# A change to a kernel

A Trainium2 kernel in Tile. Each change is traced through the code before it is run; then its result is given, and at the end why.

## The inputs

From the reference program:

~~~python
D_MODEL = 1024
BATCH = 1
SEQ = 256
DEPTH = 2
HEAD_DIM = 64
BRANCH_WIDTH = D_MODEL
N_BRANCH = 3
SSM_INNER = BRANCH_WIDTH
SSM_HEAD_DIM = 64
SSM_HEADS = SSM_INNER // SSM_HEAD_DIM
SSM_GROUPS = 4
SSM_HEADS_PER_GROUP = SSM_HEADS // SSM_GROUPS
SSM_STATE = 128
SSM_CONV_DIM = SSM_INNER + 2 * SSM_GROUPS * SSM_STATE
CONV_WIDTH = 4
SSD_CHUNK = 128
SWA_HEADS = BRANCH_WIDTH // HEAD_DIM
SWA_KV_HEADS = 4
SWA_GROUP = SWA_HEADS // SWA_KV_HEADS
SWA_WINDOW = 128
SWA_BLOCK = 128
FOX_HEADS = BRANCH_WIDTH // HEAD_DIM
FOX_BLOCK = 128
ROPE_THETA = 10000.0
NORM_EPS = 1e-6
IN_SIZES = (SSM_CONV_DIM, SSM_INNER, SSM_HEADS,
            SWA_HEADS * HEAD_DIM, SWA_KV_HEADS * HEAD_DIM, SWA_KV_HEADS * HEAD_DIM, BRANCH_WIDTH,
            FOX_HEADS * HEAD_DIM, FOX_HEADS * HEAD_DIM, FOX_HEADS * HEAD_DIM, FOX_HEADS, BRANCH_WIDTH,
            N_BRANCH * D_MODEL)
N_IN = sum(IN_SIZES)
DEPTH_2 = 1
MEM_LEN = 256
SSM_WIDTH = 512
SSM_GROUP = 16
SSM_STATE_2 = 64
def setup_inputs(seed=0):
    out = dict(first_inputs(seed))
    for name, value in second_inputs(seed + 1).items():
        if name != "x":
            out[name + "_2"] = value
    return out
def setup_inputs(seed=0):
    import zlib
    import numpy as np
    out = dict(_drawn_inputs(seed))
    spreads = {}
    factors = {'sinks': 3.731,
     'g_mem_2': 8.0,
     'lam_re_2': 64.0,
     'log_dt_2': 173.504,
     'c_im_2': 28.816,
     'g_q_2': 26.126,
     'g_k_2': 35.378,
     'g_qm_2': 6.594,
     'g_km_2': 7.961,
     'b_group_2': 52.976,
     'b_expert_2': 36.951,
     'lam_im_2': 8.0,
     'b_re_2': 8.0,
     'b_im_2': 8.0,
     'c_re_2': 8.0,
     'w_glu_2': 4.385,
     'g_ffn_2': 6.909}
    for name, (base, spread) in spreads.items():
        noise = np.random.default_rng([zlib.crc32(name.encode()), seed]).standard_normal(out[name].shape)
        drawn = base * np.exp(spread * noise) if base else spread * noise
        out[name] = __import__('jax').numpy.asarray(drawn.astype(out[name].dtype))
    for name, factor in factors.items():
        out[name] = (out[name] * factor).astype(out[name].dtype)
    return out
~~~

## The kernel

This version passes the check below. Parts that the changes do not touch are left out, as marked.

~~~python
import math
from contextlib import ExitStack, contextmanager
import numpy as np
import concourse.bass as bass
import concourse.tile as tile
from concourse import mybir
from concourse._compat import with_exitstack
import concourse._compat as _compat
def _warn_once_fixed(msg, *args, **kwargs):
    kwargs.pop("level", None)
_compat.warn_once_per_call_stack = _warn_once_fixed
_compat.log.warn_once_per_call_stack = _warn_once_fixed
# ... lines 13 to 25 left out
RAWX, RAWE = 4, 2
# ... lines 27 to 41 left out
def host_consts():
# ... lines 43 to 56 left out
    inv = np.float32(10000.0) ** (-np.arange(0, 64, 2, dtype=np.float32) / np.float32(64))
    ang = (pos[:, None] * inv[None, :]).astype(np.float32)
    c["rope"] = np.stack([np.cos(ang), np.sin(ang)]).astype(np.float32)
    inv2 = (1.0 / (np.float32(10000.0) ** (np.arange(0, 64, 2, dtype=np.float32) / np.float32(64)))).astype(np.float32)
    c["inv"] = inv2[None, :]
# ... lines 62 to 74 left out
    OFF2[_n] = _o
    _o += _s
# ... lines 77 to 93 stand in the diff
"""
TWO_PI = 6.283185
def bcast_rows(ap, n, p=128):
    return bass.AP(tensor=ap.tensor, offset=ap.offset, ap=[[0, p], [1, n]])
@with_exitstack
def tile_model(ctx: ExitStack, tc: tile.TileContext, I: dict, out: bass.AP):
    nc = tc.nc
    V, S, G, T = nc.vector, nc.scalar, nc.gpsimd, nc.tensor
    const = ctx.enter_context(tc.tile_pool(name="const", bufs=1))
# ... lines 103 to 109 stand in the diff
    lay = phase.enter_context(ExitStack())
    lc = lay.enter_context(tc.tile_pool(name="lc", bufs=1))
    common = {"th", "P", "PT", "cva", "cvt", "rstd", "rstd3", "ss", "nm", "es", "lsum"}
    def wtile(shape, dt, name, bufs=2):
        return (scope[0] if name in common else scope[-1]).tile(shape, dt, name=name, bufs=bufs)
    @contextmanager
    def scoped(name):
        with tc.tile_pool(name=name, bufs=2) as p:
            scope.append(p)
            yield
            scope.pop()
    def mm(o, l, r, start, stop):
        T.matmul(o, l, r, start=start, stop=stop)
# ... lines 123 to 125 left out
    with tc.high_priority(100000):
        nc.sync.dma_start(x[:, 0], I["x"][0, 0:128, :])
        nc.sync.dma_start(row0, bcast_rows(I["norm_w"][0], 1024))
# ... lines 129 to 144 left out
        masks = wtile([128, 3, 128], F32, name="th")
# ... lines 146 to 156 left out
    raws = [lambda: wp.tile([128, 2, 512], F32, name="wraw", bufs=RAW)]
    halves = [(lambda: wp.tile([128, 2, 512], F32R, name="whi", bufs=WHI),
               lambda: wp.tile([128, 2, 512], F32R, name="wlo", bufs=WLO))]
    wcount, scount, share, knob = [0], [0], [SH1], [0]
# ... lines 161 to 173 left out
    def wsplit(raw, n):
        scount[0] += 1
        hi, lo = (f() for f in halves[scount[0] % len(halves)])
# ... lines 177 to 180 left out
    def packed(ps, raw, xT):
        hi, lo = (w.rearrange("p a (b n) -> p (a b) n", b=4) for w in wsplit(raw, 512))
# ... lines 183 to 187 left out
    def proj_tok(xT, src, c0, n, evict, KT=8):
        hv = wload(src, c0, n, KT)
        ps = [psum.tile([128, 512], F32, name="proj", bufs=3) for _ in range(2)]
        for i, (hi, lo) in enumerate(hv):
# ... lines 192 to 202 left out
    def proj_fm(xT, src, c0, n, evict, KT=8):
        for b0 in range(0, n // 128, 2):
            ps = [psum.tile([128, 512], F32, name="proj", bufs=3) for _ in range(2)]
            for k0 in range(0, KT, 4):
                hi, lo = (w.rearrange("p a (b n) -> p (a b) n", n=256)
                          for w in wpiece4(src, k0, c0 + b0 * 128))
                xh, xl = xT[k0 // 4]
                for b in range(2):
                    cs = slice(b * 128, b * 128 + 128)
# ... lines 212 to 223 left out
    def proj_plain(xf, src, c0, n, evict, KT=8):
        ps = [psum.tile([128, 512], F32, name="proj", bufs=3) for _ in range(2)]
        for k0 in range(0, KT, 2):
# ... lines 227 to 237 left out
    def unit(claim=False, dt=F32):
        u = act.tile([128, 1024], dt, name="u", bufs=16)
        if claim:
            G.memset(u[:, 0:1].bitcast(F32), 0.0)
        return u
# ... lines 243 to 245 left out
        hi, lo = half
        tt = slice(t * 128, t * 128 + 128)
        ps = psum.tile([128, 4, 128], F32, name="tp", bufs=2)
# ... lines 249 to 262 left out
        S.activation(dst, xt, AF.Square, accum_out=ss)
        r = rstd_of(ss, 1, 1024)
        V.scalar_tensor_tensor(dst, xt, r[:, 0:1], w_ap, op0=OP.mult, op1=OP.mult)
    def load_row(ap, n, name="rowb", bufs=1):
        w = (const.tile if name == "rowb" else wtile)([128, n], F32, name=name, bufs=bufs)
        nc.sync.dma_start(w, bcast_rows(ap, n))
        return w
# ... lines 270 to 280 left out
        th = wtile([128, 512], F32, name="th")
        S.activation(th, ps, AF.Tanh, scale=0.5)
        V.scalar_tensor_tensor(th, th, 1.0, ps, op0=OP.add, op1=OP.mult)
# ... lines 284 to 291 left out
    def attn_heads(heads, scores, vsrc, pv, pcol, nS, l_out, sink=None, masks=None):
        nb = nS // 128
        nh = len(heads)
        sc = psum.tile([128, 512], F32, name="sc", bufs=2)
# ... lines 296 to 314 left out
        tp = psum.tile([128, 4, 128], F32, name="tp", bufs=2)
# ... lines 316 to 323 left out
    def head_norm(dst, pv, lsum, f=0.5, nh=8):
# ... lines 325 to 327 left out
    def layer(l):
# ... lines 329 to 356 left out
            dps = psum.tile([128, 512], F32, name="proj", bufs=3)
# ... lines 358 to 379 left out
            tp = psum.tile([128, 4, 128], F32, name="tp", bufs=2)
# ... lines 381 to 388 left out
            cw = wtile([128, 5, 16], F32, name="cw", bufs=1)
# ... lines 390 to 393 left out
            tp = psum.tile([128, 4, 128], F32, name="tp", bufs=2)
# ... lines 395 to 421 left out
            pv = psum.tile([128, 512], F32, name="pv", bufs=1)
# ... lines 423 to 454 left out
                tp = psum.tile([128, 4, 128], F32, name="tp", bufs=2)
# ... lines 456 to 461 left out
        def a_ssd(c, t):
# ... lines 463 to 465 left out
                    ps = psum.tile([128, 512], F32, name="sc", bufs=2)
# ... lines 467 to 471 left out
            pv = psum.tile([128, 512], F32, name="pv", bufs=1)
            nh = 4 // (t + 1)
            for h0 in range(8 * c, 8 * c + 8, nh):
                ps = psum.tile([128, 512], F32, name="sc", bufs=2)
# ... lines 476 to 487 left out
                E = G if knob[0] and (h0 // nh) % knob[0] == knob[0] - 1 else V
# ... lines 489 to 500 left out
            sq = wtile([128, 512], F32, name="th")
# ... lines 502 to 518 left out
        def rope(dst, src, t, nh):
# ... lines 520 to 522 left out
            u = wtile([128, 512], F32, name="th")
            uv = u[:, :nh * 32].rearrange("p (h d) -> p h d", h=nh)
            E = G if knob[0] else V
# ... lines 526 to 531 left out
        def b_rope(t):
# ... lines 533 to 540 left out
            qr = unit()
# ... lines 542 to 546 left out
                tp = psum.tile([128, 4, 128], F32, name="tp", bufs=2)
# ... lines 548 to 550 left out
            tp = psum.tile([128, 4, 128], F32, name="tp", bufs=2)
# ... lines 552 to 560 left out
            pv = psum.tile([128, 512], F32, name="pv", bufs=1)
# ... lines 562 to 575 left out
        def z(i, c):
# ... lines 577 to 581 left out
            proj_tok(xT, W, OFF1["abc"[i] + "z"] + 512 * c, 512, lambda t, ps: mul_silu2(y[:, t], ps))
# ... lines 583 to 586 left out
        def gate(i, c):
            gb = load_row(I["gate_bias"][l, i, 512 * c:512 * c + 512], 512, name="gb", bufs=2)
# ... lines 589 to 592 left out
            proj_tok(xT, W, OFF1["gates"] + 1024 * i + 512 * c, 512, ev_g)
        def pr(i, c):
            if "m" not in Q:
                Q["m"] = merged_tiles()
            cs, gt, first = slice(512 * c, 512 * c + 512), gts[i, c], ("m", c) not in Q
            E = G if knob[0] else V
            Q["m", c] = True
            def ev_p(t, ps):
                m = Q["m"][t][:, cs]
                if first:
                    V.scalar_tensor_tensor(m, gt[:, t], 1.0, ps, op0=OP.add, op1=OP.mult)
                else:
                    V.scalar_tensor_tensor(gt[:, t], gt[:, t], 1.0, ps, op0=OP.add, op1=OP.mult)
# ... lines 606 to 612 stand in the diff
        for t in range(2):
            for c in range(2):
                tsplit(merged[t][:, 512 * c:512 * c + 512], t, pair[c], scale=0.5)
        return pair
    def layer_out(l, pair):
        for c in range(2):
            cs = slice(512 * c, 512 * c + 512)
# ... lines 620 to 632 stand in the diff
        V.tensor_scalar(nn, nn, -MAGIC, None, op0=OP.add)
        c1 = 6.28125
        c2 = float(np.float32(round((2 * math.pi - c1) * 2 ** 21) / 2 ** 21))
        c3 = 2 * math.pi - c1 - c2
# ... lines 637 to 658 stand in the diff
        V.tensor_scalar(ph, p, MAGIC, -MAGIC, op0=OP.add, op1=OP.add)
        V.tensor_sub(p, p, ph)
# ... lines 661 to 667 stand in the diff
        w = unit()
        n = w[:, 0:512]
        av, bv = arg[:, 0:512], w[:, 512:1024]
        full = [128, 2, 16, 16]
        tb = tsm[:, :, None, :].to_broadcast(full)
        def times(dst, src):
            V.tensor_tensor(dst.rearrange("p (k j t) -> p k j t", k=2, j=16), tb,
                            src[:, None, :, None].to_broadcast(full), op=OP.mult)
# ... lines 676 to 679 left out
        times(bv, pl)
        V.tensor_add(av, av, bv)
# ... lines 682 to 697 stand in the diff
        V.scalar_tensor_tensor(dst, t1, -0.693359375, dst, op0=OP.mult, op1=OP.add)
        V.scalar_tensor_tensor(dst, t1, 2.12194440e-4, dst, op0=OP.mult, op1=OP.add)
        V.tensor_scalar(t1, t1, -127.0, 127.0, op0=OP.max, op1=OP.min)
        V.tensor_scalar(t3, t1, 127.0, 8388608.0, op0=OP.add, op1=OP.mult)
        V.tensor_scalar(t2, dst, 1.0 / 5040, None, op0=OP.mult)
        for k in (720, 120, 24, 6, 2, 1):
# ... lines 704 to 718 stand in the diff
        V.reciprocal(dt, dt)
        V.tensor_mul(t1, n_re, lam[:, 0])
        V.tensor_mul(t2, n_im, lam[:, 1])
        V.tensor_add(t1, t1, t2)
        V.tensor_mul(f[:, 0], t1, dt)
        V.tensor_mul(t1, n_im, lam[:, 0])
        V.tensor_mul(t2, n_re, lam[:, 1])
# ... lines 726 to 754 stand in the diff
            bbf = self.bb.rearrange("p i c n -> p (i c n)")
            for a in range(2):
                ps_ = slice(64 * a, 64 * a + 64)
                for c, op in ((0, OP.subtract), (1, OP.add)):
                    base = bbf[ps_, 128 * c + 16 * a:128 * c + 16 * a + 16]
# ... lines 760 to 773 stand in the diff
            for c in range(2):
                T.transpose(tp[:, c, :], z[:, c].rearrange("p a d -> p (a d)"), ident)
# ... lines 776 to 787 stand in the diff
                               ap=[list(base.ap[0]), [stride, 2], [0, 16], [1, 16]])
            tu = unit()
            tw, tx = tu[:, 0:512], tu[:, 512:1024]
            v4 = lambda t: t.rearrange("p (c a b) -> p c a b", c=2, a=16)
            ca, sa = (cs[:, k + 256 + 16 * j:k + 272 + 16 * j][:, None, :, None].to_broadcast(full)
                      for k in (256, 848))
# ... lines 794 to 799 stand in the diff
            for c in range(2):
                mm(bu[:, 256 * c:256 * c + 256], self.bT[q][:, 2 * i + c, :], self.u[:, q, :], True, True)
            w, h = unit(), unit()
            A, B = w[:, 0:512], w[:, 512:1024]
            v2 = lambda t: t.rearrange("p (c s) -> p c s", c=2)
            hr, hi, m = h[:, 0:256], h[:, 256:512], h[:, 512:1024]
            V.tensor_tensor(v2(A), v2(bu), ct, op=OP.mult)
            V.tensor_tensor(v2(B), v2(bu), st, op=OP.mult)
            F.tensor_add(hr, A[:, 0:256], B[:, 256:512])
            F.tensor_sub(hi, A[:, 256:512], B[:, 0:256])
            rb = self.r[:, j:j + 1].to_broadcast([128, 256])
            V.tensor_tensor_scan(m[:, 0:256], rb, hr, 0.0, op0=OP.mult, op1=OP.add)
            V.tensor_tensor_scan(m[:, 256:512], rb, hi, 0.0, op0=OP.mult, op1=OP.add)
            V.tensor_tensor(v2(A), v2(m), ct, op=OP.mult)
            V.tensor_tensor(v2(B), v2(m), st, op=OP.mult)
            o = self.h[q][i // 2][:, 512 * (i % 2):512 * (i % 2) + 512]
            E.tensor_sub(o[:, 0:256], A[:, 0:256], B[:, 256:512])
            E.tensor_add(o[:, 256:512], B[:, 0:256], A[:, 256:512])
        def end(self, q):
# ... lines 819 to 826 stand in the diff
            V.tensor_mul(t, y, y)
            V.tensor_scalar(t, t, 0.044715, 1.0, op0=OP.mult, op1=OP.add)
# ... lines 829 to 831 left out
        def glu(self):
            out_ = unit().rearrange("p (q s) -> p q s", q=4)
            raw = [raw_piece(I["w_glu_2"][0], 0, 512, k0) for k0 in (0, 2)]
            for b0 in (0, 2):
                ps = [psum.tile([128, 512], F32, name="proj", bufs=3) for _ in range(2)]
                for b in range(2):
                    cs = slice(128 * (b0 + b), 128 * (b0 + b) + 128)
                    for K in range(4):
                        mm(ps[b][:, :256], raw[K // 2][:, K % 2, cs], self.u[:, K, :], K == 0, K == 3)
                for b in range(2):
                    th = wtile([128, 256], F32, name="cva")
                    S.activation(th, ps[b][:, :256], AF.Tanh, scale=0.25)
                    V.scalar_tensor_tensor(out_[:, b0 + b, :], th, 1.0, self.u[:, b0 + b, :], op0=OP.add, op1=OP.mult)
            return out_
    def rms_heads(src, nh, hd, grow, dst):
        sq = wtile([128, 512], F32, name="th")
# ... lines 848 to 857 left out
        else:
            S.activation(sq[:, :n], src, AF.Square)
            V.tensor_reduce(ss[:, :nh], sq[:, :n].rearrange("p (h d) -> p h d", h=nh), axis=AX.X, op=OP.add)
            rs = rstd_of(ss[:, :nh], nh, hd)
# ... lines 862 to 868 stand in the diff
        V.tensor_mul(dst[:, :, 0:32], x1, c)
        V.tensor_mul(uv, x2, s)
        V.tensor_sub(dst[:, :, 0:32], dst[:, :, 0:32], uv)
        V.tensor_mul(dst[:, :, 32:64], x2, c)
        V.tensor_mul(uv, x1, s)
        V.tensor_add(dst[:, :, 32:64], dst[:, :, 32:64], uv)
    def unit_row(ap):
        w = unit()
        nc.sync.dma_start(w, bcast_rows(ap, 1024))
# ... lines 878 to 890 left out
    def mem_kv(pair):
        kmT = unit().rearrange("p (j s) -> p j s", j=4)
        vm = unit().rearrange("p (t d) -> p t d", t=2)
        gk = load_row(I["g_km_2"][0], 128, name="gkm", bufs=1)
        def ev(t, ps):
            k = wtile([128, 512], F32, name="P")
            rms_heads(ps, 4, 128, gk, k)
            tp = psum.tile([128, 4, 128], F32, name="tp", bufs=2)
            for j in range(4):
                T.transpose(tp[:, j, :], k[:, j * 128:j * 128 + 128], ident)
            S.copy(kmT[:, :, t * 128:t * 128 + 128], tp)
        proj_tok(pair, I["w_mem_kv_2"][0], 0, 512, ev)
        proj_tok(pair, I["w_mem_kv_2"][0], 512, 512, lambda t, ps: S.copy(vm[:, t], ps))
        return kmT, vm
    def final_norm(wb):
        for t in range(2):
# ... lines 907 to 909 left out
            r = rstd_of(ss, 1, 1024)
# ... lines 911 to 917 stand in the diff
            if pair is not None:
                wf = load_row(I["final_norm_w"], 1024)
# ... lines 920 to 931 stand in the diff
                final_norm(wf)
        def normed():
            nonlocal xT, xf
            xf = [unit().rearrange("p (k s) -> p k s", k=4) for _ in range(2)]
            xT = normT(x, None, wm, xf)
        def memory_kv():
            nonlocal kmT, vm
            kmT, vm = mem_kv(mpair)
        def inputs():
            nonlocal u_fm
            u_fm = unit().rearrange("p (q s) -> p q s", q=4)
            proj_fm(xT, W, OFF2["u"], 512, lambda b, ps: S.copy(u_fm[:, b, :], ps))
            s5.start(u_fm)
        gq = load_row(I["g_q_2"][0], 64, name="gq", bufs=1)
        V.tensor_scalar(gq, gq, 0.125, None, op0=OP.mult)
        gk = load_row(I["g_k_2"][0], 64, name="gk", bufs=1)
        gqm = load_row(I["g_qm_2"][0], 128, name="gqm", bufs=1)
# ... lines 949 to 951 left out
        qr, qT, iT, kT, vk = [], None, None, None, ()
        vd = wtile([128, 2, 64], F32, name="vd", bufs=1)
        wi = wtile([128, 2, 4], F32, name="wi", bufs=1)
        def ev_kv(t, ps):
# ... lines 956 to 977 stand in the diff
            iT = unit().rearrange("p (j s) -> p j s", j=4)
            kT = unit().rearrange("p (j s) -> p j s", j=4)
            G.memset(kT, 0.0)
            proj_tok(xT, W, OFF2["k"], 452, ev_kv)
            for t in range(2):
                tt = slice(t * 128, t * 128 + 128)
                tp = psum.tile([128, 4, 128], F32, name="tp", bufs=2)
                for j in range(4):
                    T.transpose(tp[:, j, :], qr[t][:, 512 + j * 128:640 + j * 128], ident)
                S.copy(iT[:, 0:2, tt], tp[:, 0:2, :])
# ... lines 988 to 990 left out
        def queries():
            nonlocal qT
            qT = unit().rearrange("p (j s) -> p j s", j=4)
            proj_tok(xT, W, OFF2["q"], 512, ev_q)
            for t in range(2):
                tp = psum.tile([128, 4, 128], F32, name="tp", bufs=2)
                for j in range(4):
                    T.transpose(tp[:, j, :], qr[t][:, j * 128:j * 128 + 128], ident)
                S.copy(qT[:, :, t * 128:t * 128 + 128], tp)
        def positions():
            nonlocal vk
# ... lines 1002 to 1004 left out
            pq = wtile([128, 2], mybir.dt.int32, name="pos_i", bufs=1)
# ... lines 1006 to 1017 left out
            vk = kh, kl, valid, isc, qf
# ... lines 1019 to 1024 left out
                ps = psum.tile([128, 512], F32, name="sc", bufs=2)
# ... lines 1026 to 1053 left out
            pv = psum.tile([128, 512], F32, name="pv", bufs=1)
# ... lines 1055 to 1063 left out
        def mem_q():
# ... lines 1065 to 1068 left out
                tp = psum.tile([128, 4, 128], F32, name="tp", bufs=2)
# ... lines 1070 to 1078 left out
            pv = psum.tile([128, 512], F32, name="pv", bufs=1)
# ... lines 1080 to 1087 left out
        def gate(i, c):
            R["gate", i, c] = gt = unit().rearrange("p (t d) -> p t d", t=2)
            (proj_plain if i == 0 else proj_tok)(xf if i == 0 else xT, W, OFF2["gates"] + 1024 * i + 512 * c, 512,
                                                 lambda t, ps: S.activation(gt[:, t], ps, AF.Tanh, scale=0.5))
        def up(i, c):
            name, w = (("ssm", "w_up_ssm_2"), ("dsa", "w_up_dsa_2"), ("mem", "w_up_mem_2"))[i]
            gt = R["gate", i, c]
# ... lines 1095 to 1098 left out
            def ev_p(t, ps):
# ... lines 1100 to 1105 left out
                else:
                    V.scalar_tensor_tensor(gt[:, t], gt[:, t], 1.0, ps, op0=OP.add, op1=OP.mult)
                    (G if i == 1 else V).tensor_add(merged[t][:, cs_], merged[t][:, cs_], gt[:, t])
            (proj_plain if i == 0 else proj_tok)([R[name]], I[w][0], 512 * c, 512, ev_p, KT=4)
        def glu():
            R["ssm"] = s5.glu()
        def ahead(n):
            for _ in range(n):
# ... lines 1114 to 1120 stand in the diff
        merged = R["merged"]
# ... lines 1122 to 1129 left out
    extra, turns, last, fetched, slots, firsts = [], [0], [], [], [], []
    flat = lambda w: w.rearrange("p a n -> p (a n)")
    kinds = dict(w=lambda: flat(wp.tile([128, 2, 512], F32, name="wraw", bufs=RAW)),
                 h=lambda: flat(wp.tile([128, 2, 512], F32, name="whi", bufs=WHI)),
                 l=lambda: flat(wp.tile([128, 2, 512], F32, name="wlo", bufs=WLO)),
# ... lines 1135 to 1141 stand in the diff
        turns[0] += 1
        if n < len(RING):
            w = kinds[RING[n]]()
            slots.append(w)
# ... lines 1146 to 1175 left out
        V.tensor_reduce(mx, v, axis=AX.X, op=OP.max)
# ... lines 1177 to 1179 left out
        V.tensor_reduce(cm, oh, axis=AX.X, op=OP.max)
# ... lines 1181 to 1199 left out
    def moe(router):
# ... lines 1201 to 1205 left out
        V.tensor_scalar(ones, upper_f, 0.0, 1.0, op0=OP.mult, op1=OP.add)
# ... lines 1207 to 1220 left out
        R_ = lambda n, name: wtile([128, 2, n], F32, name=name, bufs=1)
        b_ = lambda v, n: v[:, :, None].to_broadcast([128, 2, n])
        with tc.high_priority(HPR):
            for c in range(2):
                for t in range(2):
                    cs = slice(512 * c, 512 * c + 512)
                    tsplit(x[:, t, cs], t, pair[c])
                    sq = wtile([128, 512], F32, name="th")
                    S.activation(sq, x[:, t, cs], AF.Square, accum_out=ss[:, t, c:c + 1])
            ps = psum.tile([128, 512], F32, name="proj", bufs=3)
# ... lines 1231 to 1237 left out
            lgT = wtile([128, 512], F32, name="th")[:, 0:256]
# ... lines 1239 to 1242 left out
            tp = psum.tile([128, 4, 128], F32, name="tp", bufs=2)
            lg = wtile([128, 2, 36], F32, name="lg", bufs=1)
            for c in range(2):
                for t in range(2):
                    cs = slice(512 * c, 512 * c + 512)
# ... lines 1248 to 1256 left out
            mg, gate = (wtile([128, 2], F32, name=f"g{i}", bufs=1) for i in range(2))
# ... lines 1258 to 1270 left out
            pc = psum.tile([128, 512], F32, name="proj", bufs=3)
# ... lines 1272 to 1308 left out
            tp = psum.tile([128, 4, 128], F32, name="tp", bufs=2).rearrange("p (k a) s -> p k (a s)", k=2)
# ... lines 1310 to 1318 left out
                tp = psum.tile([128, 4, 128], F32, name="tp", bufs=2)
# ... lines 1320 to 1335 left out
            pg, pu = (psum.tile([128, 512], F32, name="proj", bufs=3) for _ in range(2))
# ... lines 1337 to 1348 left out
            hid = wtile([128, 512], F32, name="th")
# ... lines 1350 to 1353 left out
            tp = psum.tile([128, 4, 128], F32, name="tp", bufs=2)
# ... lines 1355 to 1361 left out
            po = [psum.tile([128, 512], F32, name="sc", bufs=2) for _ in range(2)]
# ... lines 1363 to 1372 left out
        def scatter(ys, c):
            cs = slice(512 * c, 512 * c + 512)
            for t in range(2):
                ps = psum.tile([128, 512], F32, name="pv", bufs=1) if t == 0 else \
                    psum.tile([128, 4, 128], F32, name="tp", bufs=2).rearrange("p a s -> p (a s)")
# ... lines 1378 to 1381 left out
        def store():
            for c in range(2):
                for t in range(2):
                    cs = slice(512 * c, 512 * c + 512)
                    nc.sync.dma_start(out[0, t * 128:(t + 1) * 128, cs], x[:, t, cs])
        xg, ohv = [], onehot(0)
        firsts.extend(unit(True) for _ in range(FIRST))
# ... lines 1389 to 1420 left out
        V.tensor_reduce(om, tm, axis=AX.X, op=OP.max)
        V.tensor_scalar(om, om, float(CAP), None, op0=OP.is_gt)
# ... lines 1423 to 1426 left out
        with tc.If(flag > 0):
# ... lines 1428 to 1433 left out
            turn, mine = wtile([128, 1], F32, name="turn", bufs=1), R_(32, "mine")
            V.memset(turn, 0.0)
            cw = wtile([128, 2], F32, name="cwo", bufs=1)
            xa = [unit().rearrange("p (k s) -> p k s", k=4) for _ in range(2)]
            for k in range(8):
                tp = psum.tile([128, 4, 128], F32, name="tp", bufs=2)
# ... lines 1440 to 1444 left out
            with tc.For_i(0, 32) as e:
# ... lines 1446 to 1450 left out
                for t in range(2):
                    ts = slice(128 * t, 128 * t + 128)
                    pg, pu = (psum.tile([128, 512], F32, name="proj", bufs=3) for _ in range(2))
                    for ps, nme in ((pg, "w_gate_2"), (pu, "w_up_2")):
                        for i in range(4):
# ... lines 1456 to 1458 left out
                            for j in range(2):
                                k = 2 * i + j
                                mm(ps, xa[k // 4][:, k % 4, ts], w[:, 512 * j:512 * j + 512], k == 0, k == 7)
                    hid = wtile([128, 512], F32, name="th")
                    S.activation(hid, pg, AF.Silu, scale=c3[:, t, 0, 2:3])
                    V.scalar_tensor_tensor(hid, hid, cw[:, t:t + 1], pu, op0=OP.mult, op1=OP.mult)
                    hT = wtile([128, 4, 128], F32, name="hT", bufs=1)
                    tp = psum.tile([128, 4, 128], F32, name="tp", bufs=2)
# ... lines 1467 to 1469 left out
                    S.copy(hT, tp)
                    po = [psum.tile([128, 512], F32, name="sc", bufs=2) for _ in range(2)]
                    for k in range(4):
                        w = ring()
                        nc.sync.dma_start(w, at("w_down_2").rearrange("(p k) n -> p k n", k=4)[:, k])
                        for c in range(2):
                            mm(po[c], hT[:, k], w[:, 512 * c:512 * c + 512], k == 0, k == 3)
                    for c in range(2):
                        cs = slice(512 * c, 512 * c + 512)
                        V.tensor_add(x[:, t, cs], x[:, t, cs], po[c])
            store()
    def run_moe(router):
        phase.close()
# ... lines 1483 to 1492 stand in the diff
    run_moe(router)
_INS = ["x", "norm_w", "w_in", "conv_w", "conv_b", "dt_bias", "a_log", "d_skip", "ssm_norm_w", "sinks", "f_bias",
        "gate_bias", "w_proj", "w_out", "final_norm_w", "mem_2", "positions_2", "g_mix_2", "g_mem_2", "w_in_2",
        "lam_re_2", "lam_im_2", "log_dt_2", "b_re_2", "b_im_2", "c_re_2", "c_im_2", "d_skip_2", "w_glu_2", "g_q_2",
# ... lines 1497 to 1515 left out
~~~

## The check

Each version is built for the chip and then run in the instruction-level simulator with its race detector on. The run must end, and the outputs must be finite and agree with the reference within bounds. A version can fail by a data race, a semaphore race, a deadlock, NaN or inf, wrong values, a read of memory that it has not written, or a refusal by the build. The simulator fills memory that was never written with NaN and refuses most reads of bytes that still belong to an earlier tile. Tile gives a tile its slot at its first write; tiles of one tag take their slots in the order in which the code first writes them, while other ready work may be reordered; a deadlock over slots is found when the kernel is built.

## Change 1, to the kernel above

~~~diff
--- before.py
+++ after.py
@@ -77,17 +77,17 @@
 MAGIC = 12582912.0
 OWN = ("b", "as_", "br", "p")
 ORDER1 = ["""
-dt cq,1 cw cv,1 ax,0/6 cv,0 cq,0/3 ck,0 bk ck,1/6 ca,0,0 ca,1,0 ad,0 ax,1 ax,2 ca,1,1 g,2,1/6 ax,3/3 as_,0,0/0
-z,2,1/0 ca,0,1 g,2,0/3 ad,1 bq,0/0 as_,0,1/3 z,2,0/0 p,2,0/1 bq,1/0 as_,1,0/2 as_,1,1/2 br,0/1 p,2,1/0 z,0,1/6
-br,1/1 ba,1,0 ba,0,0 ba,0,1 g,0,1 g,1,0/3 z,0,0/6 g,1,1 z,1,0/2 ba,1,1 g,0,0/2 p,0,0/0 z,1,1/4 p,0,1 p,1,0/0
-p,1,1/1
+dt cq,1 cw sa cv,1 sp cl ax,0/6 mat,0 cv,0 mat,1 cq,0/3 mat,2 ck,0 mat,3 bk ck,1/6 turn,0 ca,0,0 turn,1 ca,1,0
+turn,2 ad,0 ax,1 turn,3 ax,2 ca,1,1 g,2,1/6 ax,3/3 as_,0,0/0 z,2,1/0 ca,0,1 g,2,0/3 ad,1 bq,0/0 as_,0,1/3 z,2,0/0
+p,2,0/1 bq,1/0 as_,1,0/2 as_,1,1/2 br,0/1 p,2,1/0 z,0,1/6 br,1/1 ba,1,0 ba,0,0 ba,0,1 g,0,1 g,1,0/3 z,0,0/6 g,1,1
+z,1,0/2 ba,1,1 g,0,0/2 p,0,0/0 z,1,1/4 p,0,1 p,1,0/0 p,1,1/1
 """, """
-cw cv,1 dt cq,1/6 ck,0 cq,0 ck,1 cv,0/2 bq,0/3 g,2,0 ax,1/2 g,2,1/6 ca,0,0 ca,1,0 bq,1 ca,0,1 ax,2/0 ax,0 z,2,0
-ax,3 ad,0 ca,1,1 ad,1 as_,0,0/1 as_,0,1/3 z,2,1 as_,1,0 g,1,0/3 bk/3 br,0 br,1/1 as_,1,1 z,0,0 ba,0,0 p,2,1/0
-z,0,1/6 ba,0,1 p,2,0/1 ba,1,0 g,0,1/3 ba,1,1 z,1,1/4 z,1,0/2 g,1,1 g,0,0 p,0,1/0 p,0,0 p,1,0/1 p,1,1/1
+cw cv,1 dt cq,1/6 ck,0 cq,0 ck,1 cv,0/2 bq,0/3 g,2,0 ax,1/2 g,2,1/6 ca,0,0 ca,1,0 bq,1 ca,0,1 ax,2/0 ax,0 z,2,0 ax,3
+ad,0 ca,1,1 ad,1 as_,0,0/1 as_,0,1/3 z,2,1 as_,1,0 g,1,0/3 bk/3 br,0 br,1/1 as_,1,1 z,0,0 ba,0,0 p,2,1/0 z,0,1/6
+ba,0,1 p,2,0/1 ba,1,0 g,0,1/3 ba,1,1 z,1,1/4 z,1,0/2 g,1,1 g,0,0 p,0,1/0 p,0,0 p,1,0/1 p,1,1/1
 """]
 ORDER2 = """
-ahead,2 mn sa sp lo wm nt kv prep,0 u/6 b,0,1/1 keys/6 vk mem_q sel,0 queries/3 mem,0 b,0,0/3 gate,2,1/6 mem,1 b,0,3/1
+ahead,2 mn sp lo wm nt kv prep,0 u/6 b,0,1/1 keys/6 vk mem_q sel,0 queries/3 mem,0 b,0,0/3 gate,2,1/6 mem,1 b,0,3/1
 gate,2,0/0 prep,1 up,2,0 up,2,1/0 b,1,0 sel,1 b,0,2/0 b,1,1/1 end,0 dsa,0 dsa,1 gate,1,1/0 b,1,2/2 b,1,3/1
 prep,2 gate,1,0 up,1,0/6 up,1,1/3 b,2,0 end,1 prep,3 b,2,2/2 b,3,0 b,3,2 b,2,1/1 b,2,3/1 gate,0,1 gate,0,0
 b,3,1/1 end,2 b,3,3/0 end,3 glu/2 up,0,1/2 up,0,0/2 ahead,6
@@ -103,7 +103,10 @@
     wp = ctx.enter_context(tc.tile_pool(name="wp", bufs=2))
     psum = ctx.enter_context(tc.tile_pool(name="psum", bufs=1, space=PS))
     act = ctx.enter_context(tc.tile_pool(name="act", bufs=1))
-    early = ctx.enter_context(tc.tile_pool(name="early", bufs=1, side="right"))
+    dram = ctx.enter_context(tc.tile_pool(name="dram", bufs=1, space=bass.MemoryType.DRAM))
+    made = ExitStack()
+    sp = made.enter_context(tc.tile_pool(name="s5", bufs=1, side="right"))
+    early = []
     phase = ctx.enter_context(ExitStack())
     wk = phase.enter_context(tc.tile_pool(name="wk", bufs=2))
     scope = [wk]
@@ -606,7 +609,7 @@
                     E.tensor_add(m, m, gt[:, t])
             proj_tok(zp[i], I["w_proj"][l, i], 512 * c, 512, ev_p)
         steps = dict(dt=a_steps, cw=a_conv, ck=c_k, cq=c_q, cv=c_v, ca=c_att, ax=a_x, ad=a_dt, as_=a_ssd, bq=b_q, bk=b_kv, br=b_rope, ba=b_att,
-                     z=z, g=gate, p=pr)
+                     z=z, g=gate, p=pr, sa=made_.sines, sp=made_.states, cl=made_.clear, mat=made_.mat, turn=made_.turn)
         run_steps(ORDER1[l], steps, SH1)
         merged = Q["m"]
         pair = [half_pair(), half_pair()]
@@ -620,13 +623,15 @@
             proj_tok(pair, I["w_out"][l], 512 * c, 512,
                      lambda t, ps: V.tensor_add(x[:, t, cs], x[:, t, cs], ps))
     def sin_args():
-        arg = unit()[:, 0:592]
-        pi_ = wtile([128, 2], mybir.dt.int32, name="pos_i", bufs=1)
+        au = unit()
+        arg, nn, rows, inv = au[:, 0:592], au[:, 592:656], au[:, 656:784], au[:, 784:816]
+        phi = au[:, 816:864].rearrange("p (a j) -> p a j", a=3)
+        pf = au[:, 864:866]
+        pi_ = sp.tile([128, 2], mybir.dt.int32, name="pos_i", bufs=1)
         nc.sync.dma_start(pi_, I["positions_2"][0].rearrange("(t p) -> p t", p=128))
-        pf = wtile([128, 2], F32, name="pos_f", bufs=1)
         V.tensor_copy(pf, pi_)
-        inv = load_row(I["c_inv"][0], 32, name="inv", bufs=1)
-        ang, nn = arg[:, 512:576], wtile([128, 64], F32, name="angn", bufs=1)
+        nc.sync.dma_start(inv, bcast_rows(I["c_inv"][0], 32))
+        ang = arg[:, 512:576]
         V.tensor_tensor(ang.rearrange("p (t d) -> p t d", t=2), inv[:, None, :].to_broadcast([128, 2, 32]),
                         pf[:, :, None].to_broadcast([128, 2, 32]), op=OP.mult)
         V.tensor_scalar(nn, ang, 1.0 / (2 * math.pi), MAGIC, op0=OP.mult, op1=OP.add)
@@ -637,22 +642,20 @@
         for c in (c1, c2, c3):
             V.scalar_tensor_tensor(ang, nn, -c, ang, op0=OP.mult, op1=OP.add)
         V.tensor_scalar(ang, ang, 3.1415925, -3.1415925, op0=OP.min, op1=OP.max)
-        rows = wtile([128, 128], F32, name="s5rows", bufs=1)
         V.memset(rows, 0.0)
         nc.sync.dma_start(rows[0:16, :], I["lam_re_2"][0].rearrange("(j a) p -> j (a p)", a=2))
         nc.sync.dma_start(rows[32:48, :], I["lam_im_2"][0].rearrange("(j a) p -> j (a p)", a=2))
-        ld = wtile([128, 2], F32, name="s5ld", bufs=1)
+        ld = sp.tile([128, 2], F32, name="s5ld", bufs=1)
         nc.sync.dma_start(ld[64:80, :], I["log_dt_2"][0].rearrange("(j a) -> j a", a=2))
         V.tensor_copy(rows[64:80, :].rearrange("p (a n) -> p a n", a=2), ld[64:80, :, None].to_broadcast([16, 2, 64]))
         tp = psum.tile([128, 4, 128], F32, name="tp", bufs=2)
         T.transpose(tp[:, 0, :], rows, ident)
-        lam = wtile([128, 2, 16], F32, name="s5lam", bufs=1)
+        lam = sp.tile([128, 2, 16], F32, name="s5lam", bufs=1)
         V.tensor_copy(lam[:, 0], tp[:, 0, 0:16])
         V.tensor_copy(lam[:, 1], tp[:, 0, 32:48])
-        dt = wtile([128, 16], F32, name="s5dt", bufs=1)
+        dt = sp.tile([128, 16], F32, name="s5dt", bufs=1)
         V.tensor_copy(dt, tp[:, 0, 64:80])
         exp_acc(dt, dt)
-        phi = wtile([128, 3, 16], F32, name="s5phi", bufs=1)
         p, ph, pl = phi[:, 0], phi[:, 1], phi[:, 2]
         V.tensor_mul(p, lam[:, 1], dt)
         V.tensor_scalar(p, p, 1.0 / (2 * math.pi), None, op0=OP.mult)
@@ -661,7 +664,7 @@
         V.tensor_scalar(ph, p, MAGIC / 65536, -MAGIC / 65536, op0=OP.add, op1=OP.add)
         V.tensor_sub(pl, p, ph)
         V.tensor_scalar(arg[:, 576:592], p, TWO_PI, None, op0=OP.mult)
-        tsm = wtile([128, 2, 16], F32, name="tsm", bufs=1)
+        tsm = sp.tile([128, 2, 16], F32, name="tsm", bufs=1)
         for k, step in enumerate((1, 16)):
             G.iota(tsm[:, k], pattern=[[step, 16]], base=0, channel_multiplier=0,
                    allow_small_or_imprecise_dtypes=True)
@@ -682,16 +685,16 @@
         V.tensor_scalar(n, av, MAGIC, -MAGIC, op0=OP.add, op1=OP.add)
         V.tensor_sub(av, av, n)
         V.tensor_scalar(av, av, TWO_PI, None, op0=OP.mult)
-        cs = wtile([128, 1440], F32, name="cs", bufs=1)
+        cs = sp.tile([128, 1440], F32, name="cs", bufs=1)
         S.activation(cs[:, 848:1440], arg, AF.Sin)
         S.activation(cs[:, 0:256], arg[:, 0:256], AF.Sin, scale=-1.0)
         S.activation(arg, arg, AF.Abs)
         S.activation(cs[:, 256:848], arg, AF.Sin, scale=-1.0, bias=half_pi)
         return cs, lam, dt
     def exp_acc(dst, src, shape_tag="ea"):
-        t1 = wtile([128, 16], F32, name=shape_tag + "1", bufs=1)
-        t2 = wtile([128, 16], F32, name=shape_tag + "2", bufs=1)
-        t3 = wtile([128, 16], mybir.dt.int32, name=shape_tag + "3", bufs=1)
+        t1 = sp.tile([128, 16], F32, name=shape_tag + "1", bufs=1)
+        t2 = sp.tile([128, 16], F32, name=shape_tag + "2", bufs=1)
+        t3 = sp.tile([128, 16], mybir.dt.int32, name=shape_tag + "3", bufs=1)
         V.tensor_scalar(dst, src, -200.0, 200.0, op0=OP.max, op1=OP.min)
         V.tensor_scalar(t1, dst, 1.0 / math.log(2.0), MAGIC, op0=OP.mult, op1=OP.add)
         V.tensor_scalar(t1, t1, -MAGIC, None, op0=OP.add)
@@ -704,15 +707,15 @@
             V.scalar_tensor_tensor(t2, t2, 1.0 / k, dst, op0=OP.add, op1=OP.mult)
         V.scalar_tensor_tensor(dst, t2, 1.0, t3.bitcast(F32), op0=OP.add, op1=OP.mult)
     def s5_params(cs, lam, dt):
-        r = wtile([128, 16], F32, name="s5r", bufs=1)
+        r = sp.tile([128, 16], F32, name="s5r", bufs=1)
         V.tensor_mul(r, lam[:, 0], dt)
         exp_acc(r, r)
-        nt = wtile([128, 4, 16], F32, name="s5cs", bufs=1)
+        nt = sp.tile([128, 4, 16], F32, name="s5cs", bufs=1)
         n_re, n_im, t1, t2 = (nt[:, i] for i in range(4))
         V.tensor_mul(n_re, cs[:, 832:848], r)
         V.tensor_scalar(n_re, n_re, -1.0, None, op0=OP.add)
         V.tensor_mul(n_im, cs[:, 1424:1440], r)
-        f = wtile([128, 2, 16], F32, name="s5f", bufs=1)
+        f = sp.tile([128, 2, 16], F32, name="s5f", bufs=1)
         V.tensor_mul(t1, lam[:, 0], lam[:, 0])
         V.tensor_mul(t2, lam[:, 1], lam[:, 1])
         V.tensor_add(dt, t1, t2)
@@ -726,29 +729,37 @@
         V.tensor_sub(t1, t1, t2)
         V.tensor_mul(f[:, 1], t1, dt)
         return r, f
-    class S5:
-        def __init__(self, cs, r, f):
-            self.cs, self.r, self.f = cs, r, f
-            self.bT, self.h = {}, {}
-            self.pm = wtile([128, 2, 2], F32, name="s5pm", bufs=1)
+    class Made:
+        def __init__(self):
+            self.rot = [dram.tile([128, 1024], F32, name=f"rot{n}") for n in range(8)]
+            self.mats = [dram.tile([128, 2, 1024], F32, name=f"mats{n}") for n in range(4)]
+            self.misc = dram.tile([128, 144], F32, name="misc")
+        def sines(self):
+            self.par = sin_args()
+        def states(self):
+            cs = self.cs = self.par[0]
+            r, self.f = s5_params(*self.par)
+            nc.sync.dma_start(self.misc[:, 0:64], cs[:, 768:832])
+            nc.sync.dma_start(self.misc[:, 64:128], cs[:, 1360:1424])
+            nc.sync.dma_start(self.misc[:, 128:144], r)
+            self.pm = sp.tile([128, 2, 2], F32, name="s5pm", bufs=1)
             nc.sync.dma_start(self.pm.rearrange("p a b -> p (a b)"), I["c_cmask"])
-            self.dsk = wtile([128, 4], F32, name="s5d", bufs=1)
-            nc.sync.dma_start(self.dsk, I["d_skip_2"][0].rearrange("(q p) -> p q", p=128))
+        def clear(self):
             self.bb = unit().rearrange("p (i c n) -> p i c n", i=4, c=2)
             G.memset(self.bb, 0.0)
             self.cz = unit().rearrange("p (c i n) -> p c i n", c=2, i=4)
             G.memset(self.cz, 0.0)
-        def start(self, u_fm):
-            self.u = u_fm
-        def prep(self, q):
-            bs = wtile([128, 2, 4, 16], F32, name="s5b")
-            cr = wtile([128, 2, 64], F32, name="s5c")
+        def mat(self, q):
+            u = unit()
+            bs = u[:, 0:128].rearrange("p (c i h) -> p c i h", c=2, i=4)
+            cr = u[:, 128:256].rearrange("p (c d) -> p c d", c=2)
+            tb = u[:, 256:512].rearrange("p (c n) -> p c n", c=4)
+            z = u[:, 512:768].rearrange("p (c a d) -> p c a d", c=2, a=2)
             for c, (b_, c_) in enumerate((("b_re_2", "c_re_2"), ("b_im_2", "c_im_2"))):
                 nc.sync.dma_start(bs[:, c], I[b_][0].rearrange("(j a) p h -> (a p) j h", a=2)[:, 4 * q:4 * q + 4])
                 nc.sync.dma_start(cr[:, c], I[c_][0].rearrange("g h p -> (g h) p")[128 * q:128 * q + 128, :])
             fr = self.f[:, 0, 4 * q:4 * q + 4, None].to_broadcast([128, 4, 16])
             fi = self.f[:, 1, 4 * q:4 * q + 4, None].to_broadcast([128, 4, 16])
-            tb = wtile([128, 4, 64], F32, name="s5t", bufs=1)
             tbv = tb.rearrange("p c (i h) -> p c i h", i=4)
             for k, (c, ff) in enumerate(((0, fr), (1, fi), (1, fr), (0, fi))):
                 V.tensor_tensor(tbv[:, k], bs[:, c], ff, op=OP.mult)
@@ -760,14 +771,14 @@
                     dst = bass.AP(tensor=base.tensor, offset=base.offset,
                                   ap=[list(base.ap[0]), [288, 4], [1, 16]])
                     V.tensor_tensor(dst, tbv[ps_, 2 * c], tbv[ps_, 2 * c + 1], op=op)
-            bT = self.bT[q] = unit().rearrange("p (k n) -> p k n", k=8)
+            bT = unit()
             bb8 = self.bb.rearrange("p i c n -> p (i c) n")
             for k0 in (0, 4):
                 tp = psum.tile([128, 4, 128], F32, name="tp", bufs=2)
                 for k in range(4):
                     T.transpose(tp[:, k, :], bb8[:, k0 + k, :], ident)
-                S.copy(bT[:, k0:k0 + 4, :], tp)
-            z = wtile([128, 2, 2, 64], F32, name="s5z", bufs=1)
+                S.copy(bT[:, 128 * k0:128 * k0 + 512].rearrange("p (k n) -> p k n", k=4), tp)
+            nc.sync.dma_start(self.mats[q][:, 0], bT)
             V.tensor_tensor(z, cr[:, :, None, :].to_broadcast([128, 2, 2, 64]),
                             self.pm[:, :, :, None].to_broadcast([128, 2, 2, 64]), op=OP.mult)
             tp = psum.tile([128, 4, 128], F32, name="tp", bufs=2)
@@ -776,12 +787,10 @@
             czf = self.cz.rearrange("p c i n -> p (c i n)")
             dst = bass.AP(tensor=czf.tensor, offset=czf.offset, ap=[list(czf.ap[0]), [512, 2], [160, 4], [1, 32]])
             S.copy(dst, tp[:, 0:2, :].rearrange("p c (i n) -> p c i n", i=4))
-            self.h[q] = [unit() for _ in range(2)]
-        def block(self, q, i):
-            j = 4 * q + i
-            E, F = (G if knob[0] & m else V for m in (1, 2))
+            nc.sync.dma_start(self.mats[q][:, 1], czf)
+        def turn(self, j):
+            cs = self.cs
             full = [128, 2, 16, 16]
-            cs = self.cs
             def pairs(k0, stride):
                 base = cs[:, k0 + 16 * j:k0 + 16 * j + 16]
                 return bass.AP(tensor=base.tensor, offset=base.offset,
@@ -794,6 +803,31 @@
             G.tensor_tensor(v4(tw), pairs(256, 592), ca, op=OP.mult)
             G.tensor_tensor(v4(tx), pairs(0, 256), sa, op=OP.mult)
             G.tensor_tensor(tw, tw, tx, op=OP.add)
+            nc.sync.dma_start(self.rot[j // 2][:, 512 * (j % 2):512 * (j % 2) + 512], tw)
+    class S5:
+        def __init__(self):
+            self.bT, self.cz, self.rot, self.h = {}, {}, {}, {}
+            self.rr = wtile([128, 144], F32, name="s5m", bufs=1)
+            nc.sync.dma_start(self.rr, made_.misc)
+            self.rope, self.r = self.rr[:, 0:128], self.rr[:, 128:144]
+            self.dsk = wtile([128, 4], F32, name="s5d", bufs=1)
+            nc.sync.dma_start(self.dsk, I["d_skip_2"][0].rearrange("(q p) -> p q", p=128))
+        def start(self, u_fm):
+            self.u = u_fm
+        def prep(self, q):
+            b, c = unit(), unit()
+            nc.sync.dma_start(b, made_.mats[q][:, 0])
+            nc.sync.dma_start(c, made_.mats[q][:, 1])
+            self.bT[q] = b.rearrange("p (k n) -> p k n", k=8)
+            self.cz[q] = c.rearrange("p (c i n) -> p c i n", c=2, i=4)
+            self.h[q] = [unit() for _ in range(2)]
+        def block(self, q, i):
+            j = 4 * q + i
+            E, F = (G if knob[0] & m else V for m in (1, 2))
+            if j // 2 not in self.rot:
+                self.rot[j // 2] = unit()
+                nc.sync.dma_start(self.rot[j // 2], made_.rot[j // 2])
+            tw = self.rot[j // 2][:, 512 * (j % 2):512 * (j % 2) + 512]
             two = [128, 2, 256]
             ct, st = tw[:, None, 0:256].to_broadcast(two), tw[:, None, 256:512].to_broadcast(two)
             bu = psum.tile([128, 512], F32, name="sc", bufs=2)
@@ -819,8 +853,8 @@
             ps = psum.tile([128, 512], F32, name="pv", bufs=1)
             for i in range(4):
                 o = self.h[q][i // 2][:, 512 * (i % 2):512 * (i % 2) + 512]
-                mm(ps[:, 0:256], self.cz[:, 0, i, :], o[:, 0:256], i == 0, False)
-                mm(ps[:, 0:256], self.cz[:, 1, i, :], o[:, 256:512], False, i == 3)
+                mm(ps[:, 0:256], self.cz[q][:, 0, i, :], o[:, 0:256], i == 0, False)
+                mm(ps[:, 0:256], self.cz[q][:, 1, i, :], o[:, 256:512], False, i == 3)
             y = self.u[:, q, :]
             V.scalar_tensor_tensor(y, y, self.dsk[:, q:q + 1], ps[:, 0:256], op0=OP.mult, op1=OP.add)
             t = wtile([128, 256], F32, name="cva")
@@ -862,7 +896,7 @@
             V.tensor_tensor(dv, sv, rs[:, :nh, None].to_broadcast([128, nh, hd]), op=OP.mult)
         V.tensor_tensor(dv, dv, grow[:, None, :].to_broadcast([128, nh, hd]), op=OP.mult)
     def rope2(dst, src, cs, t, nh):
-        c, s = (cs[:, k + 512 + 32 * t:k + 544 + 32 * t][:, None, :].to_broadcast([128, nh, 32]) for k in (256, 848))
+        c, s = (cs[:, k + 32 * t:k + 32 * t + 32][:, None, :].to_broadcast([128, nh, 32]) for k in (0, 64))
         x1, x2 = src[:, :, 0:32], src[:, :, 32:64]
         u = wtile([128, 512], F32, name="th")
         uv = u[:, :nh * 32].rearrange("p (h d) -> p h d", h=nh)
@@ -911,7 +945,7 @@
             V.scalar_tensor_tensor(x[:, t], x[:, t], r[:, 0:1], wb, op0=OP.mult, op1=OP.mult)
     def block2(pair=None):
         W = I["w_in_2"][0]
-        mpair = xT = xf = kmT = vm = u_fm = s5 = wm = wf = par = None
+        mpair = xT = xf = kmT = vm = u_fm = s5 = wm = wf = None
         def memory_norm():
             nonlocal mpair, wf
             mpair = mem_norm()
@@ -920,12 +954,9 @@
         def norm_weights():
             nonlocal wm
             wm = unit_row(I["g_mix_2"][0])
-        def sines():
-            nonlocal par
-            par = sin_args()
         def states():
             nonlocal s5
-            s5 = S5(par[0], *s5_params(*par))
+            s5 = S5()
         def finish_layer():
             if pair is not None:
                 layer_out(1, pair)
@@ -956,22 +987,22 @@
             kn = wtile([128, 64], F32, name="kn")
             rms_heads(ps[:, 0:64], 1, 64, gk, kn)
             kk = qr[t][:, 768:896].rearrange("p (a d) -> p a d", a=2)
-            rope2(kk[:, 0:1], kn[:, None, :], par[0], t, 1)
+            rope2(kk[:, 0:1], kn[:, None, :], s5.rope, t, 1)
             V.tensor_copy(kk[:, 1], kk[:, 0])
             S.copy(vd[:, t], ps[:, 64:128])
             qn = wtile([128, 256], F32, name="cva")
             S.mul(qn, ps[:, 128:384], 0.125)
-            rope2(qr[t][:, 512:768].rearrange("p (h d) -> p h d", h=4), qn.rearrange("p (h d) -> p h d", h=4), par[0], t, 4)
+            rope2(qr[t][:, 512:768].rearrange("p (h d) -> p h d", h=4), qn.rearrange("p (h d) -> p h d", h=4), s5.rope, t, 4)
             kin = wtile([128, 64], F32, name="kn")
             S.copy(kin, ps[:, 384:448])
             kk = qr[t][:, 896:1024].rearrange("p (a d) -> p a d", a=2)
-            rope2(kk[:, 0:1], kin[:, None, :], par[0], t, 1)
+            rope2(kk[:, 0:1], kin[:, None, :], s5.rope, t, 1)
             V.tensor_copy(kk[:, 1], kk[:, 0])
             S.mul(wi[:, t], ps[:, 448:452], 0.5)
         def ev_q(t, ps):
             qn = wtile([128, 512], F32, name="P")
             rms_heads(ps, 8, 64, gq, qn)
-            rope2(qr[t][:, 0:512].rearrange("p (h d) -> p h d", h=8), qn.rearrange("p (h d) -> p h d", h=8), par[0], t, 8)
+            rope2(qr[t][:, 0:512].rearrange("p (h d) -> p h d", h=8), qn.rearrange("p (h d) -> p h d", h=8), s5.rope, t, 8)
         def keys():
             nonlocal iT, kT
             qr.extend(unit() for _ in range(2))
@@ -1114,7 +1145,7 @@
                 fetch()
         steps = dict(keys=keys, queries=queries, mem_q=mem_q, mem=memory, sel=select, dsa=dsa, gate=gate, up=up, glu=glu,
                      vk=positions, ahead=ahead,
-                     mn=memory_norm, wm=norm_weights, sa=sines, sp=states, lo=finish_layer, nt=normed, kv=memory_kv,
+                     mn=memory_norm, wm=norm_weights, sp=states, lo=finish_layer, nt=normed, kv=memory_kv,
                      u=inputs, **{n: lambda *a, n=n: getattr(s5, n)(*a) for n in ("prep", "block", "end")})
         steps["b"] = steps.pop("block")
         run_steps(ORDER2, steps, SH2)
@@ -1135,7 +1166,7 @@
                  T=lambda: flat(act.tile([128, 4, 256], F32, name="Thi", bufs=4)),
                  t=lambda: flat(act.tile([128, 4, 256], F32, name="Tlo", bufs=4)),
                  x=lambda: extra[0].tile([128, 1024], F32, name="wx", bufs=RAWX),
-                 e=lambda: early.tile([128, 1024], F32, name="we", bufs=RAWE),
+                 e=lambda: early[0].tile([128, 1024], F32, name="we", bufs=RAWE),
                  b=lambda: const.tile([128, 1024], F32, name="rowb", bufs=1), u=unit)
     def ring():
         n = turns[0]
@@ -1483,10 +1514,13 @@
         scope[:] = [ctx.enter_context(tc.tile_pool(name="moe", bufs=2))]
         extra.append(ctx.enter_context(tc.tile_pool(name="wx", bufs=1)))
         moe(router)
+    made_ = Made()
     with scoped("b1"):
         layer_out(0, layer(0))
         pair = layer(1)
     lay.close()
+    made.close()
+    early.append(ctx.enter_context(tc.tile_pool(name="early", bufs=1, side="right")))
     with scoped("b2"):
         block2(pair)
         router = router_weights()
~~~

### Trace

1. Hunks in order.
   - `ORDER1[0]`: gains `sa`, `sp`, `cl`, `mat,0..3` and `turn,0..3`. `ORDER1[1]` is only re-wrapped. `ORDER2` loses `sa`.
   - Pools: adds `dram`, and a right-side SBUF pool `s5` (`sp`) held by `made`. `early` becomes a list filled later.
   - `steps` in `layer`: binds the five new names to methods of `made_`.
   - `sin_args`: `arg, nn, rows, inv, phi, pf` become slices of one unit `au`. The small tiles go to `sp`.
   - `exp_acc` and `s5_params`: tiles move from `wtile` to `sp`.
   - `Made`: `rot` (8 DRAM tiles [128,1024]), `mats` (4 of [128,2,1024]), `misc` [128,144]; methods `sines`, `states`, `clear`, `mat`, `turn`.
   - New `S5`: `rr` loaded from `misc`. `prep` loads two units from `mats[q]`. `block` loads `rot[j // 2]` into a unit.
   - `end`: `self.cz[q]`. `rope2`: new offsets into a [128,128] slice. `block2`: `par` removed.
   - `kinds["e"]`: `early[0]`. Tail: `made_ = Made()`, `made.close()`, `early.append`.

2. Layout of `au`. `arg` 0–592, `nn` 592–656, `rows` 656–784, `inv` 784–816, `phi` 816–864 (3 × 16 = 48), `pf` 864–866. Nothing overlaps and 866 ≤ 1024. `V.memset(rows, 0.0)` precedes the three partial row fills: DMAs into rows 0–15 and 32–47, and the copy into 64–79. The transpose therefore reads written values. `inv` and `pf` are each filled before the product that uses them.

3. `misc`. `cs[:, 768:832]` goes to 0–64, `cs[:, 1360:1424]` to 64–128, `r` to 128–144. The old `rope2` read `cs` at 256 + 512 + 32t = 768 + 32t and at 848 + 512 + 32t = 1360 + 32t. The new one reads k + 32t with k = 0 and 64. For t = 1 that is 32–64 and 96–128, the same numbers. `self.r` at 128–144 is 16 columns, one per j. The values agree.

4. Does the DRAM round trip lack an order? The Trainium skill's DMA page says that two DMAs through the same engine are not ordered, and that the later one must wait on the first one's completion semaphore. Here both ends are tiles of a Tile pool, so the write and read of `misc` or `mats[q]` form a tracked dependency with a generated wait. That covers `mats[q][:, 0]` and `[:, 1]`, both written by `mat(q)` and both read by `prep(q)`.

5. `mat` for q = 0. Its unit is cut at 0–128 (2·4·16), 128–256 (2·64), 256–512 (4·64) and 512–768 (2·2·64). `bb` and `cz` are cleared by `clear`; `cl` stands before `mat,0`. `self.f` and `self.pm` come from `sp`, which also stands before. Each later `mat` overwrites the same diagonal blocks, as `prep` did, and its stores leave before the next overwrite under tile tracking. All of q = 0, 1, 2, 3 occur in `ORDER1[0]`, so all four `mats` are written.

6. How many `rot` tiles are written? The body of `turn(self, j)` is printed whole: `cs`, `full`, `pairs`, `tu = unit()`, the views, `ca, sa`, three GpSimd operations and one store:
   `nc.sync.dma_start(self.rot[j // 2][:, 512 * (j % 2):512 * (j % 2) + 512], tw)`.
   It has no loop over i; `base = cs[:, k0 + 16 * j:k0 + 16 * j + 16]` takes one j. One call fills one half of one `rot` tile.
   - turn,0: j = 0, `rot[0]` columns 0–511.
   - turn,1: j = 1, `rot[0]` columns 512–1023.
   - turn,2: j = 2, `rot[1]` columns 0–511.
   - turn,3: j = 3, `rot[1]` columns 512–1023.

   Sixteen states of j need sixteen calls to fill eight tiles.

7. Are the other twelve calls elsewhere? `ORDER1[0]` holds exactly `turn,0`, `turn,1`, `turn,2`, `turn,3`. `ORDER1[1]` holds none. The steps of `ORDER2` have no `turn` key. `Made.__init__` only allocates. `run_steps` is left out, but `mat,0..mat,3`, `b,q,i` and `p,i,c` show that a token carries its literal arguments. No printed line writes `rot[2]` to `rot[7]`.

8. Who reads them? `block(q, i)` has j = 4q + i.
   - First, `b,0,1`: j = 1, loads `rot[0]`, written. `b,0,0` reuses it.
   - `b,0,3`: j = 3, loads `rot[1]`, written.
   - `b,1,0`: j = 4, 4 // 2 = 2; `nc.sync.dma_start(self.rot[j // 2], made_.rot[j // 2])` reads `rot[2]`, which has no writer.
   - Middle, `b,2,0`: j = 8, `rot[4]`, no writer. Last, `b,3,3`: j = 15, `rot[7]`, no writer.

   The whole [128,1024] of `rot[2]` is unwritten. `tw` then feeds `ct` and `st` in the products with `bu`. This is a read of never-written memory on every schedule; any NaN follows from it.

9. The unit tag, 16 slots. The old `block` released `tu` at once; now a `rot` unit lives until its second j. Before `b,3,2` the stretch opens `rot[4]`, `[5]`, `[6]`, and that block opens `[7]`: 4 units. Also live: `bT` and `cz` for q = 2 and 3 (4), `h[2]` (2), `h[3][0]` (1), `u_fm` (1), `xf` (2, needed by the later `gate,0`). That makes 14, and `w, h` bring 16. `h[3][1]` can take the slot of `h` after the last read of `m`. If the two `merged` tiles are also units, the sum is 18 and a slot deadlock appears. Their allocation is left out, so this stays possible, not shown.

10. Right-side pools. `made.close()` precedes `early.append(...)`, and the users of `sp` are all in layer 0. `early[0]` is evaluated in a lambda only when `ring()` reaches an `e`. `ahead,2` is in `ORDER2`, run inside `block2` after the append. If layer code fetched earlier, `early[0]` would raise an index error, but no printed line does so. The `cs` tile is 1440 × 4 = 5760 bytes, and the moved tiles leave the `b2` scope. A space total cannot be formed from the printed lines.

11. Operands of the new accesses. Stores go from SBUF to DRAM on the sync queue, F32 to F32, with no cast. `S.copy(bT[:, 128 * k0:128 * k0 + 512]...)` reads PSUM and writes SBUF, at 0–512 and 512–1024. `end` indexes `self.cz[q]`, filled by `prep(q)` before `end,q` for every q. No illegal operand is found.

12. Weighing. Step 8 holds whatever the schedule does: 4 of 16 `turn` steps run, and six of eight DRAM tiles are loaded without ever being written. The slot pressure of step 9 could stop the build sooner, but it depends on an unseen allocation. NaN in the output would only be the consequence of the same read. The forecast is a failure as a read of memory never written, first at `b,1,0` on `rot[2]`.

Verdict before the run: it reads memory that it has not written, or goes out of bounds (chance of passing: 3 in 100).

### Result

The version deadlocked.

~~~text
DeadlockException: Deadlock detected!
Tile wraw_11397 (needed by I-11398, InstDMACopy from kernel.py::224) is waiting for a slot of tag 'wraw' (without tag= or offset=, a tile's tag is its name) of pool 'wp' (bufs=5); all of that tag's slots are held by wraw_11306, wraw_11312, wraw_11318, wraw_11324, wraw_11395.
Tile proj_11305 (needed by I-11310, InstMatmult from kernel.py::125) is waiting for a slot of tag 'proj' (without tag= or offset=, a tile's tag is its name) of pool 'psum' (bufs=3); all of that tag's slots are held by proj_11275, proj_11276, proj_11304.
Tile sc_11259 (needed by I-11260, InstMatmult from kernel.py::125) is waiting for a slot of tag 'sc' (without tag= or offset=, a tile's tag is its name) of pool 'psum' (bufs=2); all of that tag's slots are held by sc_11229, sc_11244.
Tile pv_11378 (needed by I-11379, InstMatmult from kernel.py::125) is waiting for a slot of tag 'pv' (without tag= or offset=, a tile's tag is its name) of pool 'psum' (bufs=1); all of that tag's slots are held by pv_11347.
Tile u_11232 (needed by I-11234, InstTensorTensor from kernel.py::840) is waiting for a slot of tag 'u' (without tag= or offset=, a tile's tag is its name) of pool 'act' (bufs=16); all of that tag's slots are held by u_10498, u_10499, u_10987, u_10988, u_10991, u_10992, u_11154, u_11187, u_11188, u_11191, u_11193, u_11210, u_11227, u_9322, u_9323, u_9580.
If the tiles on a line above must be live at the same time, raise bufs= for their tag or give some of them another tag.
  line 1546, in kernel: with _tile.TileContext(nc, schedule_with_timeline_sim=True) as tc:
~~~

## Trying a fix

Step 9 found it: `u_11232` is `w` of `b,3,2`. Slots `u_11154`, `u_11193`, `u_11210` and `u_11227` are the cached `rot` units, likely beside two `merged` units. A repair must keep one half per block. Steps 6 to 8 also hold: twelve `turn` calls are missing.

~~~diff
--- before.py
+++ after.py
@@ -610,5 +610,6 @@
             proj_tok(zp[i], I["w_proj"][l, i], 512 * c, 512, ev_p)
         steps = dict(dt=a_steps, cw=a_conv, ck=c_k, cq=c_q, cv=c_v, ca=c_att, ax=a_x, ad=a_dt, as_=a_ssd, bq=b_q, bk=b_kv, br=b_rope, ba=b_att,
-                     z=z, g=gate, p=pr, sa=made_.sines, sp=made_.states, cl=made_.clear, mat=made_.mat, turn=made_.turn)
+                     z=z, g=gate, p=pr, sa=made_.sines, sp=made_.states, cl=made_.clear, mat=made_.mat,
+                     turn=lambda q: [made_.turn(4 * q + i) for i in range(4)])
         run_steps(ORDER1[l], steps, SH1)
         merged = Q["m"]
@@ -807,5 +808,5 @@
     class S5:
         def __init__(self):
-            self.bT, self.cz, self.rot, self.h = {}, {}, {}, {}
+            self.bT, self.cz, self.h = {}, {}, {}
             self.rr = wtile([128, 144], F32, name="s5m", bufs=1)
             nc.sync.dma_start(self.rr, made_.misc)
@@ -825,8 +826,6 @@
             j = 4 * q + i
             E, F = (G if knob[0] & m else V for m in (1, 2))
-            if j // 2 not in self.rot:
-                self.rot[j // 2] = unit()
-                nc.sync.dma_start(self.rot[j // 2], made_.rot[j // 2])
-            tw = self.rot[j // 2][:, 512 * (j % 2):512 * (j % 2) + 512]
+            tw = unit()[:, 0:512]
+            nc.sync.dma_start(tw, made_.rot[j // 2][:, 512 * (j % 2):512 * (j % 2) + 512])
             two = [128, 2, 256]
             ct, st = tw[:, None, 0:256].to_broadcast(two), tw[:, None, 256:512].to_broadcast(two)
~~~

At `b,2,1` thirteen units stay live: `xf` 2, `u_fm` 1, `merged` 2, and four for each of q = 2 and 3. The table half, `w` and `h` make exactly 16. Each block now frees its table, and four `turn` steps write all sixteen halves, each with a transient unit. The risks are the zero spare at the peak and an unseen unit. The count rests on the held list, so passing is likely. Chance of passing: 83 in 100.

The patched version passed the check.

The patched version passed, though it was not run on a chip. The patch cures the fault for the check and gives up a part of the change: one table load per pair of blocks becomes two, each of half the width. The try's sentence that a repair "must keep one half per block" is too strict: any repair will do that keeps the live units within the sixteen slots, such as a step order that ends each pair sooner. The run confirms that the units fit, not the exact peak of 16, since `merged` as units is a guess. The `turn` hunk was not tested alone. `c` of `prep`, held until `end`, is another place to save slots.

## Why change 1 failed

The deciding rule, from the check's text, is that a tag's tiles get their slots in the order in which the code first writes them. A slot that only a later block frees is out of reach if that block's own units queue behind the waiting one. Before the change, `tu` held the table for one block only, and `cz` was one unit for all q. The second fault has its own rule: memory must be written before it is read, and one call of `turn` fills only one half.

On a chip. The build stops while the instructions are being ordered, so no program exists and nothing reaches a chip.

The trace in hindsight. Step 9 held the answer: "If the two `merged` tiles are also units, the sum is 18 and a slot deadlock appears." It counted 14 correctly, and the message shows 16 held before `w`. The step then left the case as "possible, not shown". `merged[t][:, cs_]` shows two wide tiles live across the `up` steps, and a `rot` unit kept over a whole stretch against the old `tu` shows how much the load grew. The allocation itself is left out, so the count stayed conditional.

Step 12 ranked the faults wrongly. It put a read at run time ahead of a deadlock that the build finds before any program exists, so likelihood and position were mixed. Its verdict, a read of memory not written, was therefore not what the check reported, and "on every schedule" in step 8 is too strong, since no schedule was ever completed.

Steps 6 to 8 hold as code reading: `rot[2]` to `rot[7]` had no printed writer. How the simulator would report the read was never seen, because the build stopped first. The patched version does not have this fault, since each of its four `turn` steps now makes four calls.

To carry over. When a change keeps a scratch tile of a shared tag alive until a later step, list every tile of that tag live at the fullest point of the step order, with `w` and `h` added. If the sum exceeds `bufs` and the releasing step's own tiles are first written later, or that step needs the waiting tile, rank that build deadlock above any fault that needs the kernel to run.
